# A change to a kernel

A Trainium2 kernel in raw Bass. Each change is traced through the code before it is run; then its result is given, and at the end why.

## The inputs

From the reference program:

~~~python
D_MODEL = 2048
BATCH = 1
SEQ = 256
DEPTH = 1
HEAD_DIM = 128
NSA_HEADS = 8
NSA_KV_HEADS = 2
CMP_LEN = 32
CMP_STRIDE = 16
CMP_HIDDEN = 2 * HEAD_DIM
SEL_BLOCK = 64
SEL_TOP_N = 16
NSA_WINDOW = 512
NSA_Q_CHUNK = 64
SWA_HEADS = 8
SWA_KV_HEADS = 2
SWA_WINDOW = 128
MOBA_HEADS = 8
MOBA_KV_HEADS = 2
MOBA_BLOCK = 256
MOBA_TOP_K = 3
MOBA_Q_CHUNK = 16
BAND_BLOCK = 128
N_BUCKETS = 32
BUCKET_MAX_DIST = 128
TOTAL_HEADS = NSA_HEADS + SWA_HEADS + MOBA_HEADS
N_BRANCHES = 3
MIX_WIDTH = NSA_HEADS * HEAD_DIM
D_FF = 4 * D_MODEL
RMS_EPS = 1e-6
NEG_INF = -1e30
FORCE_SCORE = 1e30
TINY = 1e-30
SPLIT_POINTS = tuple(int(v) for v in np.cumsum(SPLIT_SIZES)[:-1])
D_IN = sum(SPLIT_SIZES)
DEPTH_2 = 2
CHUNK = 64
Q_BLOCK = 128
NORM_EPS = 1e-6
A_HEADS = 8
A_HEAD_DIM = 128
IDX_HEADS = 16
IDX_DIM = 64
TOPK_MAX = 256
POOL_WINDOWS = (2, 4, 8, 16)
POOL_GROUP = 256
POOL_WIDTH = POOL_GROUP * len(POOL_WINDOWS)
C_HEADS = 8
Q_LORA = 512
KV_LORA = 256
QK_NOPE = 128
QK_ROPE = 64
def setup_inputs(seed=0):
    out = dict(first_inputs(seed))
    for name, value in second_inputs(seed + 1).items():
        if name != "x":
            out[name + "_2"] = value
    return out
def setup_inputs(seed=0):
    import zlib
    import numpy as np
    out = dict(_drawn_inputs(seed))
    spreads = {}
    factors = {'swa_sinks': 4.01,
     'norm_mix': 3.519,
     'q_norm_g_2': 8.0,
     'kv_norm_g_2': 4.335,
     'lru_ba_2': 200.0,
     'lru_bx_2': 153.408,
     'lru_conv_b_2': 64.0,
     'lru_wa_2': 35.768,
     'lru_lambda_2': 26.432,
     'lru_conv_w_2': 8.0,
     'lru_wx_2': 8.0}
    for name, (base, spread) in spreads.items():
        noise = np.random.default_rng([zlib.crc32(name.encode()), seed]).standard_normal(out[name].shape)
        drawn = base * np.exp(spread * noise) if base else spread * noise
        out[name] = jnp.asarray(drawn.astype(out[name].dtype))
    for name, factor in factors.items():
        out[name] = (out[name] * factor).astype(out[name].dtype)
    return out
~~~

## The kernel

This version passes the check below. Parts that the changes do not touch are left out, as marked.

~~~python
from contextlib import ExitStack
import numpy as np
import concourse.bass as bass
from concourse import mybir
F32 = mybir.dt.float32
F32R = mybir.dt.float32r
I32 = mybir.dt.int32
ALU = mybir.AluOpType
ACT = mybir.ActivationFunctionType
AX = mybir.AxisListType.X
P = 128
TOK = 256
# ... lines 13 to 18 left out
RING = 8
SPLIT = 4
CHUNK = 1024
A_TAIL = 268
AB_TAIL = 368
BW = 512
NCH = 8
# ... lines 26 to 54 left out
def shape_tables():
# ... lines 56 to 70 left out
    k1, k0 = np.arange(256)[None, :], np.arange(128)[None, :]
    ok = np.concatenate([k1 < ((P + i) // 64 + 1) * 64, k0 < (i // 64 + 1) * 64], 1)
# ... lines 73 to 85 left out
def build_program(nc, d):
    with ExitStack() as ctx:
        def sb(name, shape, dt=F32):
            return ctx.enter_context(nc.sbuf_tensor(name, shape, dt))
        def sem(name):
            return ctx.enter_context(nc.semaphore(name))
        xres = sb("xres", [P, 2, D])
        rows_guard = [nc.sbuf_tensor("l_rows", [P, 2, KT * TOK], F32), nc.sbuf_tensor("m_rows", [P, 2, KT * TOK], F32)]
        l_rows, m_rows = [g.__enter__() for g in rows_guard]
        for g in reversed(rows_guard):
# ... lines 96 to 104 stand in the diff
        cx_guard = [nc.sbuf_tensor("cx_hi", [P, 8, TOK], F32R), nc.sbuf_tensor("cx_lo", [P, 8, TOK], F32R)]
        cx = tuple(g.__enter__() for g in cx_guard)
        for g in reversed(cx_guard):
            g.__exit__(None, None, None)
        late = sb("late", [P, 4096])
        main = sb("main", [P, 11136])
        ps = ctx.enter_context(nc.psum_tensor("ps", [P, 8, 512], F32))
# ... lines 112 to 120 left out
        raw_in = [sem(f"raw_in{i}") for i in range(RING)]
        hi_done, lo_done, chunk_used = sem("hi_done"), sem("lo_done"), sem("chunk_used")
# ... lines 123 to 142 left out
        ST = {n: st[:, 2 * i:2 * i + 2] for i, n in enumerate(
# ... lines 144 to 167 left out
        cst = sb("cst", [P, 48 + 16 + 32 + 240 + 30 + 256 + 8])
# ... lines 169 to 189 left out
        hg = view(late, 2264, 2, 2, 30)
        rel4 = late[:, 2384:2416]
        hgr = main[0:30, T0:T0 + 512]
        cwin = [main[:, T0 + 480 * j:T0 + 480 * (j + 1)] for j in range(4)]
        ch = tuple(m[:, 0:8, :].rearrange("p a b -> p (a b)")[:, 0:1920].rearrange("p (s l c) -> p s l c", s=2, l=32) for m in mh)
        def wait(eng, s, v):
            if not isinstance(v, int) or v > 0:
# ... lines 197 to 232 stand in the diff
                    xl = lhs[1][:, kt, tt * P:(tt + 1) * P]
                    o = out[:, tt, :]
                    nc.tensor.matmul(o, xh, hi[:, j, :], start=first and j == 0, stop=False)
                    nc.tensor.matmul(o, xh, lo[:, j, :], start=False, stop=False)
                    m = nc.tensor.matmul(o, xl, hi[:, j, :], start=False, stop=last and j == len(kts) - 1)
            m.then_inc(chunk_used, 1)
        def mm_block(pe, q, u, par, lhs, k0=0, nch=NCH, kt0=0, w=BW, hook=None, need=None, turns=None,
                     hook_at=1, each=None, turn_at=1):
            if turns is not None:
                turns(0)
            wait(pe, acc_free, u - 1)
            for c in range(nch):
                if turns is not None:
# ... lines 246 to 251 left out
                elif need is not None and c % 2 == 0:
                    pe.wait_ge(need[0], need[1] + c // 2 + 1)
                mm_chunk(pe, q, k0 + c, lhs, (kt0 + 2 * c, kt0 + 2 * c + 1), acc(par, w), c == 0, c == nch - 1, w)
                if c == hook_at and hook is not None:
                    hook()
                if each is not None:
                    each(c)
        def turn(pe, t, rows, ready, n=4):
            pe.wait_ge(*ready)
            wait(pe, lhs_ready, t)
# ... lines 262 to 265 left out
        def turn_hi(act, t, dst, gain=None, n=4):
            act.wait_ge(tp_done, t + 1)
            if gain is None:
                i = nc.scalar.activation(dst[0], tp4, ACT.Copy)
            else:
                for j in range(n):
                    i = nc.scalar.activation(dst[0][:, j, :], tp4[:, j, :], ACT.Copy, scale=gain[:, j:j + 1])
# ... lines 273 to 275 left out
        def turn_lo(dve, t, dst, gain=None, n=4):
            if gain is None or n < 4:
                dve.wait_ge(thi_done, t + 1)
            if gain is None:
# ... lines 280 to 306 left out
        def units_a():
            us = []
            for h in range(HEADS):
# ... lines 310 to 312 left out
                for b, (kc, vcol) in enumerate(((1536, 1792), (2048, 2304))):
# ... lines 314 to 329 left out
        def pe_attend(pe, us, n0, e0, g0, T, between=None):
            for i in range(len(us) + 4):
                if i < len(us) and (us[i].new_q or us[i].new_k):
                    u, e = us[i], e0 + turned_by(us, i) - 1
                    wait(pe, at_qk, e + 1 - len(T["bt"]))
                    src = [(j, a) for j, a in enumerate(u.q) if u.new_q] + [(2 + j, a) for j, a in enumerate(u.k) if u.new_k]
# ... lines 336 to 339 left out
                if 0 <= j < len(us):
# ... lines 341 to 343 left out
                    wait(pe, at_l, n + 1 - len(T["bs"]))
                    sc = ps[:, bank(T, "bs", n), :]
                    w1, w0 = u.w
                    for o, tt, w in ((sc[:, 0:w1], 1, w1), (sc[:, w1:w1 + w0], 0, w0)):
                        m = nc.tensor.matmul(o, qs[:, tt * P:(tt + 1) * P], kt[:, 0:w], start=True, stop=u.rope is None)
                        if u.rope is not None:
# ... lines 350 to 352 left out
                if 0 <= j < len(us):
                    u, n = us[j], n0 + j
                    pe.wait_ge(at_p, n + 1)
                    wait(pe, at_ptc, n + 1 - len(T["bp"]))
# ... lines 357 to 364 left out
                if 0 <= j < len(us):
# ... lines 366 to 368 left out
                    if u.first:
                        wait(pe, at_o, g + 1 - len(T["bo"]))
# ... lines 371 to 377 left out
        def act_attend(act, us, n0, e0, g0, T, between=None):
            ends = [j for j, u in enumerate(us) if u.last]
            for i in range(len(us) + out_lag(T)):
# ... lines 381 to 393 left out
                if i < len(us) and (us[i].new_q or us[i].new_k):
# ... lines 395 to 397 left out
                    wait(act, at_s, n0 + (before[-1] if before else 0))
# ... lines 399 to 403 left out
                if 0 <= j < len(us) and us[j].last:
                    u, g = us[j], g0 + ends.index(j)
                    act.wait_ge(at_pv, n0 + j + 1)
                    nc.scalar.activation(u.out[0], ps[:, bank(T, "bo", g), 0:TOK], ACT.Copy).then_inc(at_ohi, 1)
        def dve_attend(dve, us, n0, g0, T, chain, between=None):
            ends = [j for j, u in enumerate(us) if u.last]
            for i in range(len(us) + out_lag(T)):
# ... lines 411 to 426 left out
                if 0 <= j < len(us):
# ... lines 428 to 431 left out
                    wait(dve, at_pt, n - 2)
# ... lines 433 to 437 left out
                    if u.sink is not None:
# ... lines 439 to 441 left out
                if between is not None:
                    between(i)
                j = i - 3
                if 0 <= j < len(us):
                    u, n = us[j], n0 + j
                    dve.wait_ge(at_pt, n + 1)
                    wait(dve, at_pv, n - 1)
# ... lines 449 to 457 left out
        def pool_attend(pool, us, n0, T):
            for j, u in enumerate(us):
# ... lines 460 to 496 left out
        pos_i, pos_f, freq_sb = sb("pos_i", [P, 2], I32), main[:, 10688:10690], main[:, 10690:10722]
# ... lines 498 to 511 left out
        O2, O4, O6 = 2, 4, 6
        UP_CHUNKS = (2, 4, 6, 7, 8, 9, 10)
        Q_AB, Q_ABO, Q_F0, Q_CD, Q_UP, Q_CDO, Q_F1 = 68, 79, 83, 107, 113, 114, 118
# ... lines 515 to 531 left out
        AB_BLOCKS = [(AB_KI + AB_TAIL * j, AB_TAIL) for j in range(3)] + [(AB_QI + BW * j, BW) for j in range(2)]
        AB_BLOCKS += [(BW * j, BW) for j in range(6)]
        AB_POOL = 5
        CD_BLOCKS = ((832, 512), (1344, 512), (1856, 512), (2368, 512), (0, 512), (512, 320))
        CD_LRU = 4
        A_BLOCKS = ((1024, BW), (0, BW), (512, BW), (1536, BW), (2048, A_TAIL), (2048 + A_TAIL, A_TAIL))
        BOTH, LAST = "ASASASASASASASA", "AAASAAASAA"
        A_ORDER = [(b, c) for b in (0, 1) for c in range(NCH)]
        for b, plan in ((2, BOTH), (3, BOTH), (4, LAST)):
# ... lines 541 to 546 stand in the diff
        AMID_A, AMID_B, AMID_C = (4, 1, 32), (36, 1, 48), (4, 2, 24)
        OUT_ORDER = [(b, 1) for b in (1, 2, 3)] + [(0, 1), (0, 0)] + [(b, 0) for b in (1, 2, 3)]
        OUT_PARTS, OUT_ENDS = 12, (20, 24, 28, 32)
        AMID_OUT = (0, 1, OUT_PARTS)
        def amid(plan, i):
            return min(plan[2], plan[0] + plan[1] * (i + 1))
        def split_to(plan, i):
            return amid(plan, i - 1) + SPLIT
        block = ctx.enter_context(nc.Block())
        @block.sync
        def _(sp):
            def load_x(j):
                sp.dma_start(xres[:, :, BW * j:BW * (j + 1)],
                             d["x"][:, BW * j:BW * (j + 1)].rearrange("(t p) n -> p t n", p=P)).then_inc(x_in[j], 16)
            sp.dma_start(ident[:], d["ident"]).then_inc(head_in, 16)
            load_x(0)
            sp.dma_start(pk[:], d["pack"]).then_inc(head_in, 16)
            c, w = A_BLOCKS[0]
            for k in range(NCH):
                load_block(sp, 0, wi, 2 * P * k, c, width=w, nch=1, k0=k)
                if k < 3:
                    load_x(k + 1)
            for k in range(NCH, len(A_ORDER)):
                b, c = A_ORDER[k]
                if b is None:
                    rows = d["cmp_w1"][c // NCH][4 * P * (c % NCH):4 * P * (c % NCH + 1), :]
                    load_chunk(sp, 0, k, rows.rearrange("(k p) n -> p k n", p=P))
                else:
                    col, w = A_BLOCKS[b]
                    load_block(sp, 0, wi, 2 * P * c, col, width=w, nch=1, k0=k)
            for b in range(6):
                load_block(sp, Q_B + b, wi, 0, A_COLS + GATE_COLS + BW * b)
            for m in range(3):
                with sp.Fori(1, 3) as i:
                    q = Q_M + 6 * m - 3 + 3 * i
                    for e in range(2):
                        load_block(sp, q, wi, 0, MERGE0 + D * m + BW * (e - 2) + 2 * BW * i, k0=12 * e)
                        load_block(sp, q, d["w_branch"][m], 0, BW * (e - 2) + 2 * BW * i, nch=4, k0=12 * e + 8)
            for b in range(4):
                load_block(sp, Q_O + b, d["w_out"], 0, BW * b)
            with sp.Fori(0, 4) as g:
                for b in range(4):
                    load_block(sp, Q_MLP + b + 8 * g, d["w_mlp_in"], 0, BW * b + D * g)
                w_down = d["w_mlp_out"][bass.ds(D * g, D), :]
                for b in range(4):
                    load_block(sp, Q_MLP + 4 + b + 8 * g, w_down, 0, BW * b)
            wab = d["ab_w_in"]
            for b, (c, w) in enumerate(AB_BLOCKS):
                o = 0 if b < AB_POOL else O2
                if b == AB_POOL:
                    for x in range(2):
                        load_chunk(sp, Q_AB + b, x, d["pool_w"][BW * x:BW * (x + 1), :].rearrange("(k p) n -> p k n", p=P))
                    load_block(sp, Q_AB + b, wab, 0, c, width=w, k0=o, nch=6)
                    for x in range(2):
                        sp.wait_ge(pool_pe, x + 1)
                        load_block(sp, Q_AB + b, wab, 256 * (6 + x), c, width=w, k0=o + 6 + x, nch=1)
                else:
                    load_block(sp, Q_AB + b, wab, 0, c, width=w, k0=o)
            def load_out(q, o, w):
                for n, (b, h) in enumerate(OUT_ORDER):
                    load_block(sp, q, w, 1024 * h, BW * b, k0=o + 4 * n, nch=4)
            def load_ffn(q, o, layer):
                up, down = d["ffn_up"][layer], d["ffn_down"][layer]
                for g in range(2):
                    with sp.Fori(0, 4) as j:
                        load_block(sp, q + 12 * g + 2 * j, up, 0, D * g + BW * j, k0=o)
                        load_block(sp, q + 12 * g + 1 + 2 * j, up, 0, FF2 + D * g + BW * j, k0=o)
                    for b in range(4):
                        load_block(sp, q + 12 * g + 8 + b, down, D * g, BW * b, k0=o)
            load_out(Q_ABO, O2, d["ab_w_out"])
            load_ffn(Q_F0, O2, 0)
            wcd = d["cd_w_in"]
            for b, (c, w) in enumerate(CD_BLOCKS):
                if b == CD_LRU:
                    for x, name in enumerate(("lru_wa", "lru_wx")):
                        load_chunk(sp, Q_CD + b, O2 + x, d[name].rearrange("(n p) c -> p n c", p=P))
                    load_block(sp, Q_CD + b, wcd, 0, c, width=w, k0=O4, nch=6)
                    for x in range(2):
                        sp.wait_ge(lru_pe, 2 * x + 2)
                        load_block(sp, Q_CD + b, wcd, 256 * (6 + x), c, width=w, k0=O4 + 6 + x, nch=1)
                else:
                    load_block(sp, Q_CD + b, wcd, 0, c, width=w, k0=O2 if b < CD_LRU else O4)
            for c in range(6):
                load_chunk(sp, Q_UP, O4 + c, d["w_q_up"][:, 256 * c:256 * (c + 1)].rearrange("(k p) n -> p k n", p=P))
            for c in range(4):
                load_chunk(sp, Q_UP, O4 + 6 + c, d["w_kv_up"][:, BW * c:BW * (c + 1)].rearrange("(k p) n -> p k n", p=P))
            load_out(Q_CDO, O6, d["cd_w_out"])
            load_ffn(Q_F1, O6, 1)
            for b in range(4):
                sp.wait_ge(out_ready, b + 1)
                sp.dma_start(d["out"][:, BW * b:BW * (b + 1)].rearrange("(t p) n -> p t n", p=P),
                             xres[:, :, BW * b:BW * (b + 1)]).then_inc(out_st, 16)
            sp.wait_ge(out_st, 64)
        @block.gpsimd
        def _(pool):
# ... lines 642 to 671 left out
            pool.sem_inc(merged, 1)
# ... lines 673 to 681 left out
            pool.wait_ge(chunk_used, 8 * Q_O)
# ... lines 683 to 726 left out
        def _(pe):
            pe.wait_ge(head_in, 32)
            def turn_x(j):
                turn(pe, j, xres[:, :, BW * j:BW * (j + 1)], (x_in[j], 16))
            mm_block(pe, 0, 0, 0, lh, need=(lhs_ready, 0), turns=turn_x, turn_at=0)
            def turn_cmp():
                turn(pe, T_CMP, zA[:, :, 1024:1536], (acc_free, 1))
            mm_block(pe, 1, 1, 1, lh, hook=turn_cmp)
            def cmp_chunk(n, k):
                s, c = n // NCH, n % NCH
# ... lines 737 to 744 stand in the diff
                    nc.tensor.matmul(o, ch[0][:, s, l, :], whi[:, j, :], start=l == 0, stop=False)
                    nc.tensor.matmul(o, ch[0][:, s, l, :], wlo[:, j, :], start=False, stop=False)
                    m = nc.tensor.matmul(o, ch[1][:, s, l, :], whi[:, j, :], start=False, stop=l == CMP_LEN - 1)
                m.then_inc(chunk_used, 1)
            for k in range(2 * NCH, A_END[4]):
                b, c = A_ORDER[k]
                if b is None:
                    cmp_chunk(c, k)
                else:
                    if c == 0:
                        pe.wait_ge(acc_free, b - 1)
                    w = A_BLOCKS[b][1]
                    mm_chunk(pe, 0, k, lh, (2 * c, 2 * c + 1), acc(b % 2, w), c == 0, c == NCH - 1, w)
                if (b, c) == (3, NCH - 1):
# ... lines 759 to 782 left out
            mm_block(pe, 7, 5, 1, lh, w=A_BLOCKS[5][1], each=cmp_end)
# ... lines 784 to 807 left out
            for n in (2, 3):
                mm_block(pe, Q_M + 3, U_M + 2 * n, 0, lh, k0=12 * (n - 2))
                mm_block(pe, Q_M + 3, U_M + 2 * n + 1, 1, mh, k0=12 * (n - 2) + 8, nch=4)
            with pe.Fori(0, 2) as i:
                for e in range(2):
                    q, u = Q_M + 6 + 3 * i, U_M + 8 + 2 * e + 4 * i
                    mm_block(pe, q, u, 0, lh, k0=12 * e)
                    mm_block(pe, q, u + 1, 1, mh, k0=12 * e + 8, nch=4, kt0=8)
            for n in range(4):
# ... lines 817 to 821 left out
                mm_block(pe, q, u, 0, lh, k0=12 * (n % 2), hook=hook)
                if n == 0:
                    pe.wait_ge(at_o, G_END)
                mm_block(pe, q, u + 1, 1, cx, k0=12 * (n % 2) + 8, nch=4)
# ... lines 826 to 856 left out
            def pool_product(b):
                pe.wait_ge(pool_dve, 1 + 3 * b)
                pe.wait_ge(raw_in[b], 16 * (Q_AB + AB_POOL + 1))
# ... lines 860 to 862 left out
                for j in range(4):
# ... lines 864 to 868 left out
                    if (b, j) == (0, 0):
                        m.then_inc(chunk_used, 2)
                m.then_inc(pool_pe, 1)
            def index_step(p):
# ... lines 873 to 879 left out
                if p < IDX_HEADS // 2:
                    wait(pe, ix_q, p)
# ... lines 882 to 884 left out
                if p > 0:
                    pe.wait_ge(ix_q, p + 1)
                    for e in range(2):
                        h = 2 * (p - 1) + e
                        wait(pe, ix_r, h - 1)
# ... lines 890 to 893 left out
            for b, (c, w) in enumerate(AB_BLOCKS):
# ... lines 895 to 906 left out
                if b == AB_POOL:
                    pe.wait_ge(lo_done, 8 * (Q_AB + b) + 2)
# ... lines 909 to 933 left out
            def ffn(q, o, u, t, x_t, h):
                for g in range(2):
                    def pair(j, first=False):
# ... lines 937 to 940 left out
                        mm_block(pe, q + 12 * g + 2 * j, u + 12 * g + 2 * j, 0 if u % 2 == 0 else 1, lh, k0=o,
                                 need=(lhs_ready, x_t) if first and g == 0 else None, hook=None if first else before,
                                 turns=new_x(x_t) if first and g == 0 else None)
                        mm_block(pe, q + 12 * g + 2 * j + 1, u + 12 * g + 2 * j + 1, 1 if u % 2 == 0 else 0, lh, k0=o, hook=mine)
# ... lines 945 to 947 left out
                    for b in range(4):
                        def last():
                            turn(pe, t + 8 * g + 7, hid2, (acc_free, u + 12 * g + 8))
                        mm_block(pe, q + 12 * g + 8 + b, u + 12 * g + 8 + b, (u + b) % 2, mh, k0=o,
                                 need=(hid_ready, h + 4 * g) if b == 0 else None, hook=last if b == 0 else None)
            mixer_out(Q_ABO, O2, U_ABO, (pool_dve, 6), ud, N_D, E_D, G_D)
            ffn(Q_F0, O2, U_F0, T_F0, T_ABX, 0)
            def lru_round(n):
                if n == 0:
                    pe.wait_ge(lo_done, 8 * (Q_CD + CD_LRU) + O2 + 2)
# ... lines 958 to 962 left out
                pe.wait_ge(raw_in[O2 + x], 16 * (Q_CD + CD_LRU + 1))
                lw = raw[:, O2 + x, :].rearrange("p (n c) -> p n c", n=LRU_T)
                for j in range(4):
                    t = 4 * (n % 2) + j
                    m = nc.tensor.matmul(pool_out[:, j, :], lw[:, t, :], xc[:, t, :], start=True, stop=True)
                    if (n, j) == (0, 0):
                        m.then_inc(chunk_used, 2)
                m.then_inc(lru_pe, 1)
            for b, (c, w) in enumerate(CD_BLOCKS):
                def each(c, b=b):
                    if (b, c) == (CD_LRU, 0):
# ... lines 974 to 977 left out
                    if b == CD_LRU and c in (3, 4):
# ... lines 979 to 981 left out
                if b == CD_LRU:
                    lru_round(0)
                mm_block(pe, Q_CD + b, U_CD + b, (U_CD + b) % 2, lh, k0=O2 if b < CD_LRU else O4, w=w,
# ... lines 985 to 987 left out
            for c in range(6):
                u = U_UP + c // 2
                pe.wait_ge(acc_free, u - 1)
                mm_chunk(pe, Q_UP, O4 + c, mh, (8, 9, 10, 11), ps[:, 2 * (u % 2):2 * (u % 2) + 2, 256 * (c % 2):256 * (c % 2 + 1)], True, True, 256)
            for c in range(4):
                u = U_UP + 3 + c
                pe.wait_ge(acc_free, u - 1)
                mm_chunk(pe, Q_UP, O4 + 6 + c, mh, (12, 13), acc(u % 2), True, True)
# ... lines 996 to 1003 left out
        def _(act):
            aseq = [0]
            def squares(rows, col, sums):
                for tt in range(2):
                    wait(act, squares_done, aseq[0] - 1)
# ... lines 1009 to 1014 left out
            def scaled(b, u, used, dst, scale, par, w=BW, func=ACT.Copy):
                act.wait_ge(chunk_used, used)
# ... lines 1017 to 1020 left out
            for j in range(4):
                turn_hi(act, j, tiles(lh, 4 * j), gains("norm_mix")[:, 4 * j:4 * j + 4])
                split_hi(act, 0, (2 * j, 2 * j + 1))
                if j == 1:
                    squares(xres[:, :, 0:BW], 0, ssp)
                if j > 0:
                    squares(xres[:, :, BW * j:BW * (j + 1)], j, ssp)
            root(0, ST["root"], ST["mean"])
            act.wait_ge(stat_v, 2)
# ... lines 1030 to 1060 stand in the diff
                nc.scalar.activation(zA[:, tt, A_COLS - n:A_COLS], acc(1, n)[:, tt, :], ACT.Copy, scale=ST["rstd"][:, tt:tt + 1])
            for tt in range(2):
                i = nc.scalar.activation(gsb[:, 1 - tt, :], ps[:, 2 + tt, n:A_TAIL], ACT.Sigmoid, scale=ST["rstd"][:, tt:tt + 1])
            i.then_inc(acc_free, 1)
            def bc_amid(plan, i):
                done, before = amid(plan, i - 1), amid(plan, i - 2)
                if i > 0 and done // 8 > before // 8:
# ... lines 1068 to 1070 left out
                split_hi(act, Q_B, range(SPLIT if i == 0 else split_to(plan, i - 1), split_to(plan, i)))
            act_attend(act, ua, 0, 0, 0, TA, lambda i: bc_amid(AMID_A, i))
            scaled(0, U_C, 8 * Q_C + 8, lambda tt: zC[:, tt, 0:BW], ST["rstd"], 0)
            split_hi(act, Q_B, range(split_to(AMID_A, len(ua) + 3), AMID_B[0] + SPLIT))
# ... lines 1075 to 1078 left out
            def merge_amid(i):
# ... lines 1080 to 1083 left out
                split_hi(act, Q_M, range(SPLIT if i == 0 else split_to(AMID_C, i - 1), split_to(AMID_C, i)))
            act_attend(act, uc, N_C, E_C, G_C, TA, merge_amid)
            split_hi(act, Q_M, (28, 29))
            def gate_unit(q, e, u):
                split_hi(act, q, range(12 * e + 6, 12 * e + 12))
                act.wait_ge(acc_free, u)
                scaled(0, u, 8 * q + 12 * e + 8, lambda tt: sg[:, tt, :], ST["rstd"], 0, func=ACT.Sigmoid)
                split_hi(act, q, range(12 * e + 12, 12 * e + 18))
            for n in (2, 3):
                split_hi(act, Q_M, range(12 * n + 6, 12 * n + 12))
                gate_block(n)
                split_hi(act, Q_M, range(12 * n + 12, 12 * n + 18))
# ... lines 1096 to 1101 left out
            for b in range(4):
                split_hi(act, Q_O + b, range(6, 12))
                act.wait_ge(acc_free, U_O + b + 1)
                squares(xres[:, :, BW * b:BW * (b + 1)], b, ssp)
                split_hi(act, Q_O + b, (12, 13))
# ... lines 1107 to 1109 left out
            def mlp_group(q, u, t, last=False):
                for b in range(4):
                    split_hi(act, q + b, range(6, 12))
                    wait(act, tp_done, t + b)
                    scaled(b, u + b, 8 * (q + b) + 8, lambda tt: hid[:, tt, :], ST["rstd"], b % 2, func=ACT.Relu)
                    split_hi(act, q + b, (12, 13))
                    turn_hi(act, t + b, tiles(mh, 4 * b))
                for b in range(4):
                    split_hi(act, q + 4 + b, range(6, 12))
# ... lines 1119 to 1121 left out
                    split_hi(act, q + 4 + b, (12, 13))
# ... lines 1123 to 1131 left out
            def pool_in(b):
                act.wait_ge(pool_seq, 1)
                act.wait_ge(tp_done, T_PU + b + 1)
                wait(act, pool_pe, b)
                nc.scalar.activation(pu[:, :, PAD:], tp4, ACT.Copy).then_inc(thi_done, 1)
            def pool_hi(b):
                act.wait_ge(pool_dve, 2 + 3 * b)
                nc.scalar.activation(mh[0][:, 8 + 4 * b:12 + 4 * b, :], pb[:, :, PAD:], ACT.Copy).then_inc(pool_act, 1)
            def index_step(p):
                if p == 0:
                    act.wait_ge(ix_t, 1)
                    nc.scalar.activation(kiT, ps[:, 5, 0:TOK], ACT.Copy).then_inc(ix_q, 1)
                if p < IDX_HEADS // 2:
                    act.wait_ge(ix_t, p + 2)
                    wait(act, ix_s, 2 * (p - 1))
                    nc.scalar.activation(TD["qk"][p % 2][:, 0:TOK], ps[:, 4 + p % 2, 0:TOK], ACT.Copy).then_inc(ix_q, 1)
                if p > 0:
                    for e in range(2):
                        h = 2 * (p - 1) + e
                        act.wait_ge(ix_s, h + 1)
                        wait(act, ix_d, h - 1)
                        nc.scalar.activation(relu_h[e], ps[:, 6 + e, 0:384], ACT.Relu).then_inc(ix_r, 1)
            for b, (c, w) in enumerate(AB_BLOCKS):
                o, q = (0 if b < AB_POOL else O2), Q_AB + b
                if b == AB_POOL:
                    pool_in(1)
                    pool_hi(0)
                    split_hi(act, q, (6, 7))
                if b == AB_POOL + 2:
                    index_step(8)
                for x in range(6):
                    if b == AB_POOL + 1:
# ... lines 1164 to 1166 left out
                    split_hi(act, q, (o + 6 + x,))
                scaled(0, 0, 8 * q + o + 8, lambda tt: zab[:, tt, c:c + w], ST["rstd12"], b % 2, w=w)
                if b < 10:
                    for x in range(2):
                        if b == AB_POOL + 1:
                            index_step(6 + x)
                        split_hi(act, q, (o + 12 + x,))
                if b == 3:
                    pool_in(0)
            def mixer_out(q, o, u, us, n, e, g, k, t, gain):
                act_attend(act, us, n, e, g, TD, lambda i: split_hi(
# ... lines 1178 to 1194 left out
            def ffn(q, o, u, t, c0, layer, end):
                act.wait_ge(gain_in, 16 * (4 + 4 * layer))
                for g in range(2):
                    for j in range(4):
                        for val in range(2):
# ... lines 1200 to 1203 left out
                            wait(act, tp_done, tn)
# ... lines 1205 to 1210 left out
                            if not val:
                                wait(act, hid_ready, 8 * layer + 4 * g + j)
# ... lines 1213 to 1218 left out
                            if val:
                                n = (cn + 1) // 2
                                act.wait_ge(conv_ready, n)
                                nc.scalar.activation(mh[0][:, 4 * j:4 * j + 4, :], cg, ACT.Copy).then_inc(hid_hi, 1)
# ... lines 1223 to 1251 left out
            def turned_in(b):
                act.wait_ge(tp_done, T_CD + b + 1)
                if b < 2:
                    nc.scalar.activation(xin[:, 4 * b:4 * b + 4, 3:], tp4, ACT.Copy).then_inc(thi_done, 1)
                else:
                    nc.scalar.activation(gy[:, 4 * b - 8:4 * b - 4, :], tp4, ACT.Gelu_apprx_tanh).then_inc(thi_done, 1)
            for b, (c, w) in enumerate(CD_BLOCKS):
                q, o = Q_CD + b, O2 if b < CD_LRU else O4
                if b == CD_LRU:
                    for x in range(2):
                        lru_gates(x)
                        split_hi(act, q, (o + 4 + x,))
                for x in range(2 if b == 0 else 0, 6):
                    if b == CD_LRU and x == 1:
# ... lines 1266 to 1268 left out
                    if b == CD_LRU and x == 4:
                        lru_exp()
                    if b == CD_LRU + 1 and x == 0:
                        lru_tanh()
                    if b == CD_LRU + 1 and x == 5:
# ... lines 1274 to 1276 left out
                    split_hi(act, q, (o + 6 + x,))
                    if x == 2 and 0 < b < CD_LRU:
# ... lines 1279 to 1284 left out
                if b < 5:
                    split_hi(act, q, (o + 12, o + 13))
# ... lines 1287 to 1295 left out
            for j, n in enumerate(UP_CHUNKS):
                split_hi(act, Q_UP, range(O4 + 4 + (UP_CHUNKS[j - 1] if j else 0), O4 + 4 + n))
                z, c = (zq, BW * j) if j < 3 else (zkv, BW * (j - 3))
                scaled(0, 0, 8 * Q_UP + O4 + n, lambda tt: z[:, tt, c:c + BW], ST["rq"] if j < 3 else ST["rkv"], (U_UP + j) % 2)
            act.wait_ge(lru_v, 3)
            nc.scalar.activation(mh[0][:, 8:16, :], xc, ACT.Copy).then_inc(lru_a, 1)
            act.wait_ge(tp_done, T_QR + 1)
            nc.scalar.activation(krT, tp4[:, 0, :], ACT.Copy).then_inc(thi_done, 1)
            act.wait_ge(tp_done, T_QR + 2)
            nc.scalar.activation(qrT, tp4, ACT.Copy).then_inc(thi_done, 1)
# ... lines 1306 to 1309 left out
        def _(dve):
# ... lines 1311 to 1315 left out
            def mean_square(n, out, sums, width=D):
                dve.wait_ge(squares_done, n)
                chain(nc.vector.tensor_reduce(out, sums, AX, ALU.add))
                nc.vector.tensor_scalar(out, out, 1.0 / width, EPS, ALU.mult, ALU.add).then_inc(stat_v, 1)
# ... lines 1320 to 1344 left out
                    s = slice(N_CMP * (x % 2), N_CMP * (x % 2 + 1))
                    i = nc.vector.tensor_tensor(ch[1][:, x // 2, :, s], cwin[x].rearrange("p (l c) -> p l c", l=CMP_LEN),
                                                ch[0][:, x // 2, :, s].bitcast(F32), ALU.subtract)
                i.then_inc(lhs_ready, 1)
            dve.wait_ge(head_in, 32)
            for j in range(4):
                turn_lo(dve, j, tiles(lh, 4 * j), gains("norm_mix")[:, 4 * j:4 * j + 4])
# ... lines 1352 to 1365 stand in the diff
            chain(nc.vector.tensor_tensor(sp_z, sp_z, sp_e, ALU.mult))
            chain(nc.vector.tensor_tensor(sp_e, sp_z, sp_z, ALU.mult))
            chain(nc.vector.tensor_scalar(sp_t, sp_e, 1.0 / 15, None, ALU.mult))
            for n in (13, 11, 9, 7, 5, 3):
                chain(nc.vector.scalar_tensor_tensor(sp_t, sp_t, 1.0 / n, sp_e, ALU.add, ALU.mult))
# ... lines 1371 to 1383 stand in the diff
            dve.wait_ge(tb_in, BIAS_IN)
            def bc_amid(plan, i):
                split_lo(dve, Q_B, range(SPLIT if i == 0 else split_to(plan, i - 1), split_to(plan, i)))
            dve_attend(dve, ua, 0, 0, TA, chain, lambda i: bc_amid(AMID_A, i))
            split_lo(dve, Q_B, range(split_to(AMID_A, len(ua) + 3), AMID_B[0] + SPLIT))
            dve.wait_ge(tb_in, 2 * BIAS_IN)
# ... lines 1390 to 1392 left out
            def branch_block(n):
                dve.wait_ge(chunk_used, 8 * Q_M + 12 * n + 12)
                dve.wait_ge(acc_free, U_M + 2 * n + 1)
                nc.vector.tensor_tensor(mix[n], mix[n], acc(0 if n < 2 else 1), ALU.mult).then_inc(acc_free, 1)
            def merge_amid(i):
# ... lines 1398 to 1401 left out
                split_lo(dve, Q_M, range(SPLIT if i == 0 else split_to(AMID_C, i - 1), split_to(AMID_C, i)))
            dve_attend(dve, uc, N_C, G_C, TA, chain, merge_amid)
            split_lo(dve, Q_M, (28, 29))
            for n in (2, 3):
                split_lo(dve, Q_M, range(12 * n + 6, 12 * n + 16))
                branch_block(n)
                split_lo(dve, Q_M, (12 * n + 16, 12 * n + 17))
            def branch_unit(q, e, u, dst, merges=None):
                split_lo(dve, q, range(12 * e + 6, 12 * e + 16))
                dve.wait_ge(chunk_used, 8 * q + 12 * e + 12)
                dve.wait_ge(acc_free, u)
                if merges is not None:
                    wait(dve, merged, merges)
                nc.vector.tensor_tensor(dst, sg, acc(1), ALU.mult).then_inc(acc_free, 1)
                split_lo(dve, q, (12 * e + 16, 12 * e + 17))
# ... lines 1417 to 1422 left out
            def add_x(q, u, b):
                dve.wait_ge(chunk_used, 8 * q + 8)
# ... lines 1425 to 1427 left out
            for b in range(4):
                split_lo(dve, Q_O + b, range(6, 12))
                add_x(Q_O + b, U_O + b, b)
                split_lo(dve, Q_O + b, (12, 13))
# ... lines 1432 to 1435 left out
            def mlp_group(q, u, t, last=False):
                for b in range(4):
                    split_lo(dve, q + b, range(6, 12))
                    dve.wait_ge(acc_free, u + b + 1)
                    nc.vector.tensor_tensor(hid, hid, hid, ALU.mult).then_inc(rows_ready, 1)
                    split_lo(dve, q + b, (12, 13))
                    turn_lo(dve, t + b, tiles(mh, 4 * b))
                for b in range(4):
                    split_lo(dve, q + 4 + b, range(6, 12))
                    add_x(q + 4 + b, u + 4 + b, b)
                    split_lo(dve, q + 4 + b, (12, 13))
# ... lines 1447 to 1462 left out
            split_lo(dve, Q_AB, range(6, 14))
# ... lines 1464 to 1483 left out
            def pool_sums(b):
                dve.wait_ge(aux_in, 16)
                dve.wait_ge(thi_done, T_PU + b + 1)
                dve.sem_inc(lhs_ready, 1)
# ... lines 1488 to 1509 left out
            def index_step(p):
                for h in range(max(2 * p - 2, 0), 2 * p):
                    dve.wait_ge(ix_r, h + 1)
                    wait(dve, ix_d, h)
# ... lines 1514 to 1557 left out
            def store_m(used, u, par, b, add):
                dve.wait_ge(chunk_used, used)
# ... lines 1560 to 1586 left out
            def mixer_out(q, o, u, us, n, g, parts):
                def out_amid(i):
                    done = amid(AMID_OUT, i - 1)
                    if i > 0 and done % 4 == 0 and done > amid(AMID_OUT, i - 2):
                        dve.wait_ge(chunk_used, 8 * q + o + done)
# ... lines 1592 to 1596 left out
                for b, end in enumerate(OUT_ENDS):
                    split_lo(dve, q, range(o + at, o + end + SPLIT))
                    at = end + SPLIT
                    dve.wait_ge(chunk_used, 8 * q + o + end)
# ... lines 1601 to 1672 left out
            for b in range(6):
# ... lines 1674 to 1676 left out
                for x in range(2 if b == 0 else 0, 8 if b < 5 else 6):
                    split_lo(dve, q, (o + 6 + x,))
                    if x == 2 and 0 < b < 5:
                        dve.wait_ge(thi_done, T_CD + b)
                        dve.sem_inc(lhs_ready, 1)
# ... lines 1682 to 1722 left out
            k1, k2 = zc[:, :, 768:800], zc[:, :, 800:832]
# ... lines 1724 to 1738 left out
            for n in range(2):
                dve.wait_ge(thi_done, T_QR + n + 1)
                dve.sem_inc(lhs_ready, 1)
# ... lines 1742 to 1791 left out
~~~

## The check

Each version is built for the chip and then run in the instruction-level simulator with its race detector on. The run must end, and the outputs must be finite and agree with the reference within bounds. A version can fail by a data race, a semaphore race, a deadlock, NaN or inf, wrong values, a read of memory that it has not written, or a refusal by the build. The simulator fills memory that was never written with NaN and refuses most reads of bytes that still belong to an earlier tile.

## Change 1, to the kernel above

~~~diff
--- before.py
+++ after.py
@@ -96,9 +96,11 @@
             g.__exit__(None, None, None)
         lh = (sb("l_hi", [P, KT, TOK], F32R), sb("l_lo", [P, KT, TOK], F32R))
         mh = (sb("m_hi", [P, KT, TOK], F32R), sb("m_lo", [P, KT, TOK], F32R))
-        raw = sb("raw", [P, RING, CHUNK])
-        w_hi = sb("w_hi", [P, SPLIT, CHUNK], F32R)
-        w_lo = sb("w_lo", [P, SPLIT, CHUNK], F32R)
+        raw_guard = nc.sbuf_tensor("raw", [P, RING, CHUNK], F32)
+        raw = raw_guard.__enter__()
+        raw_guard.__exit__(None, None, None)
+        w_lo = sb("w_lo", [P, RING, CHUNK], F32R)
+        w_hi = sb("w_hi", [P, RING, CHUNK], F32R)
         ident = sb("ident_sb", [P, P])
         pk = sb("pk_sb", [P, PACK_N])
         st = sb("stats", [P, 128])
@@ -197,36 +199,38 @@
                 eng.wait_ge(s, v)
         def load_chunk(sp, q, k, src):
             n, w = src.shape[1], src.shape[2]
-            wait(sp, lo_done, 8 * q + k - RING + 1)
+            wait(sp, chunk_used, 8 * q + k - RING + 1)
             sp.dma_start(raw[:, k % RING, 0:n * w].rearrange("p (a b) -> p a b", a=n), src).then_inc(raw_in[k % RING], 16)
         def load_block(sp, q, w, row0, col, width=BW, nch=NCH, k0=0, kt=2):
             for c in range(nch):
                 rows = w[row0 + P * kt * c:row0 + P * kt * (c + 1), :]
                 src = rows[:, bass.ds(col, width)]
                 load_chunk(sp, q, k0 + c, src.rearrange("(k p) n -> p k n", p=P))
-        def split_hi(act, q, ks, n=CHUNK):
+        def width(q, k):
+            return WIDTH.get(8 * q + k, CHUNK) if isinstance(q, int) else CHUNK
+        def split_hi(act, q, ks):
             for k in ks:
+                n = width(q, k)
                 wait(act, raw_in[k % RING], 16 * (q + k // RING + 1))
-                wait(act, chunk_used, 8 * q + k - SPLIT + 1)
-                nc.scalar.activation(w_hi[:, k % SPLIT, 0:n], raw[:, k % RING, 0:n], ACT.Copy).then_inc(hi_done, 1)
-        def split_lo(dve, q, ks, n=CHUNK):
+                if n == 0:
+                    act.wait_ge(hi_done, 8 * q + k)
+                    act.sem_inc(hi_done, 1)
+                    continue
+                nc.scalar.activation(w_hi[:, k % RING, 0:n], raw[:, k % RING, 0:n], ACT.Copy).then_inc(hi_done, 1)
+        def split_lo(dve, q, ks):
             for k in ks:
+                n = width(q, k)
                 dve.wait_ge(hi_done, 8 * q + k + 1)
-                nc.vector.tensor_tensor(w_lo[:, k % SPLIT, 0:n], raw[:, k % RING, 0:n], w_hi[:, k % SPLIT, 0:n].bitcast(F32),
+                if n == 0:
+                    dve.wait_ge(lo_done, 8 * q + k)
+                    dve.sem_inc(lo_done, 1)
+                    continue
+                nc.vector.tensor_tensor(w_lo[:, k % RING, 0:n], raw[:, k % RING, 0:n], w_hi[:, k % RING, 0:n].bitcast(F32),
                                         ALU.subtract).then_inc(lo_done, 1)
-        def a_width(k):
-            b, c = A_ORDER[k] if k < len(A_ORDER) else (0, 0)
-            return CHUNK if b is None else 2 * A_BLOCKS[b][1]
-        def split_hi_a(act, k0, k1):
-            for k in range(k0, k1):
-                split_hi(act, 0, (k,), a_width(k))
-        def split_lo_a(dve, k0, k1):
-            for k in range(k0, k1):
-                split_lo(dve, 0, (k,), a_width(k))
         def mm_chunk(pe, q, k, lhs, kts, out, first, last, w=BW):
             pe.wait_ge(lo_done, 8 * q + k + 1)
-            hi = w_hi[:, k % SPLIT, 0:len(kts) * w].rearrange("p (a b) -> p a b", b=w)
-            lo = w_lo[:, k % SPLIT, 0:len(kts) * w].rearrange("p (a b) -> p a b", b=w)
+            hi = w_hi[:, k % RING, 0:len(kts) * w].rearrange("p (a b) -> p a b", b=w)
+            lo = w_lo[:, k % RING, 0:len(kts) * w].rearrange("p (a b) -> p a b", b=w)
             for j, kt in enumerate(kts):
                 for tt in range(2):
                     xh = lhs[0][:, kt, tt * P:(tt + 1) * P]
@@ -541,6 +545,11 @@
             s0 = sum(n is None for n, _ in A_ORDER)
             A_ORDER += [(b, plan[:i].count("A")) if kind == "A" else (None, s0 + plan[:i].count("S")) for i, kind in enumerate(plan)]
         A_ORDER += [(5, c) for c in range(NCH)]
+        WIDTH = {k: 2 * A_BLOCKS[b][1] for k, (b, c) in enumerate(A_ORDER) if b is not None}
+        WIDTH.update({8 * Q_AB + 8 * b + c: 2 * AB_TAIL for b in range(3) for c in range(NCH)})
+        WIDTH.update({8 * (Q_CD + 5) + O4 + c: 2 * CD_BLOCKS[5][1] for c in range(NCH)})
+        WIDTH.update({8 * (Q_AB + AB_POOL) + x: 0 for x in range(2)})
+        WIDTH.update({8 * (Q_CD + CD_LRU) + O2 + x: 0 for x in range(2)})
         A_END = [A_ORDER.index((b, NCH - 1)) + 1 for b in range(6)]
         CMP_END = A_ORDER.index((None, 15)) + 1
         assert len(A_ORDER) == 8 * Q_B
@@ -737,8 +746,8 @@
                 if n == 0:
                     pe.wait_ge(lhs_ready, T_CMP + 1)
                 pe.wait_ge(lo_done, k + 1)
-                whi = w_hi[:, k % SPLIT, :].rearrange("p (a b) -> p a b", a=4)
-                wlo = w_lo[:, k % SPLIT, :].rearrange("p (a b) -> p a b", a=4)
+                whi = w_hi[:, k % RING, :].rearrange("p (a b) -> p a b", a=4)
+                wlo = w_lo[:, k % RING, :].rearrange("p (a b) -> p a b", a=4)
                 o = ps[0:30, 4 + s, 0:256]
                 for j in range(4):
                     l = 4 * c + j
@@ -1030,31 +1039,31 @@
             def rows_a(b):
                 c, w = A_BLOCKS[b]
                 scaled(b, b, A_END[b], lambda tt: zA[:, tt, c:c + w], ST["rstd"], b % 2, w=w)
-            split_hi_a(act, 8, A_END[0] + SPLIT)
+            split_hi(act, 0, range(8, A_END[0] + SPLIT))
             rows_a(0)
-            split_hi_a(act, A_END[0] + SPLIT, A_END[1])
+            split_hi(act, 0, range(A_END[0] + SPLIT, A_END[1]))
             act.wait_ge(cw_ready, 1)
             for x in range(4):
                 i = nc.scalar.activation(ch[0][:, x // 2, :, N_CMP * (x % 2):N_CMP * (x % 2 + 1)],
                                          cwin[x].rearrange("p (l c) -> p l c", l=CMP_LEN), ACT.Copy)
             i.then_inc(thi_done, 1)
-            split_hi_a(act, A_END[1], A_END[1] + SPLIT)
+            split_hi(act, 0, range(A_END[1], A_END[1] + SPLIT))
             rows_a(1)
-            split_hi_a(act, A_END[1] + SPLIT, A_END[1] + SPLIT + 2)
+            split_hi(act, 0, range(A_END[1] + SPLIT, A_END[1] + SPLIT + 2))
             act.wait_ge(sp_v, 1)
             nc.scalar.activation(sp_e, sp_t, ACT.Exp).then_inc(sp_a, 1)
-            split_hi_a(act, A_END[1] + SPLIT + 2, A_END[2] + SPLIT)
+            split_hi(act, 0, range(A_END[1] + SPLIT + 2, A_END[2] + SPLIT))
             rows_a(2)
-            split_hi_a(act, A_END[2] + SPLIT, A_END[3] + SPLIT)
+            split_hi(act, 0, range(A_END[2] + SPLIT, A_END[3] + SPLIT))
             rows_a(3)
-            split_hi_a(act, A_END[3] + SPLIT, A_END[4] + SPLIT)
+            split_hi(act, 0, range(A_END[3] + SPLIT, A_END[4] + SPLIT))
             rows_a(4)
             act.wait_ge(chunk_used, CMP_END)
             nc.scalar.activation(hgr.rearrange("p (s h) -> p s h", s=2), ps[0:30, 4:6, 0:256], ACT.Gelu_apprx_tanh).then_inc(cmp_gelu, 1)
-            split_hi_a(act, A_END[4] + SPLIT, A_END[4] + SPLIT + 2)
+            split_hi(act, 0, range(A_END[4] + SPLIT, A_END[4] + SPLIT + 2))
             act.wait_ge(cmp_pe, 1)
             nc.scalar.activation(hg.rearrange("p a b c -> p (a b c)"), ps[:, 4, 0:120], ACT.Copy).then_inc(cmp_gelu, 1)
-            split_hi_a(act, A_END[4] + SPLIT + 2, A_END[5] + SPLIT)
+            split_hi(act, 0, range(A_END[4] + SPLIT + 2, A_END[5] + SPLIT))
             act.wait_ge(chunk_used, A_END[5])
             n = A_TAIL - GATE_COLS
             for tt in range(2):
@@ -1352,14 +1361,14 @@
                 split_lo(dve, 0, (2 * j, 2 * j + 1))
             mean_square(8, ST["mean"], ssp)
             inverse(0, ST["rstd"], ST["root"])
-            split_lo_a(dve, 8, A_END[0] + SPLIT + 2)
+            split_lo(dve, 0, range(8, A_END[0] + SPLIT + 2))
             dve.wait_ge(small_in, 16 * N_SMALL)
             windows()
-            split_lo_a(dve, A_END[0] + SPLIT + 2, A_END[1])
+            split_lo(dve, 0, range(A_END[0] + SPLIT + 2, A_END[1]))
             windows_lo()
-            split_lo_a(dve, A_END[1], A_END[1] + SPLIT)
+            split_lo(dve, 0, range(A_END[1], A_END[1] + SPLIT))
             softplus_in()
-            split_lo_a(dve, A_END[1] + SPLIT, A_END[2])
+            split_lo(dve, 0, range(A_END[1] + SPLIT, A_END[2]))
             dve.wait_ge(sp_a, 1)
             chain(nc.vector.tensor_scalar(sp_t, sp_e, 2.0, None, ALU.add))
             chain(nc.vector.reciprocal(sp_z, sp_t))
@@ -1371,13 +1380,13 @@
             chain(nc.vector.scalar_tensor_tensor(sp_t, sp_t, 1.0, sp_z, ALU.add, ALU.mult))
             chain(nc.vector.scalar_tensor_tensor(sp_t, sp_t, 2.0, sp_m, ALU.mult, ALU.add))
             nc.vector.tensor_scalar(decay, sp_t, -8.0, None, ALU.mult)
-            split_lo_a(dve, A_END[2], A_END[3] + SPLIT + 2)
+            split_lo(dve, 0, range(A_END[2], A_END[3] + SPLIT + 2))
             bias_rows()
-            split_lo_a(dve, A_END[3] + SPLIT + 2, A_END[5] + 2)
+            split_lo(dve, 0, range(A_END[3] + SPLIT + 2, A_END[5] + 2))
             dve.wait_ge(cmp_pe, 2)
             nc.vector.tensor_copy(kct, ps[:, 5, 0:30])
             nc.vector.tensor_copy(vc[0:N_CMP, :, :], ps[0:N_CMP, 6:8, 0:P]).then_inc(cmp_done, 1)
-            split_lo_a(dve, A_END[5] + 2, A_END[5] + SPLIT)
+            split_lo(dve, 0, range(A_END[5] + 2, A_END[5] + SPLIT))
             dve.wait_ge(acc_free, 6)
             nc.vector.tensor_tensor(gcm, gsb.rearrange("p s (h b) -> p s h b", b=3)[:, :, :, 0],
                                     ccon[:, 30:32].unsqueeze(2).to_broadcast([P, 2, 8]), ALU.mult)
~~~

### Trace

1. The diff, hunk by hunk.
 - Allocation: `raw` is opened and closed at once. `w_lo` and then `w_hi` follow, each [P, RING, CHUNK] instead of [P, SPLIT, CHUNK].
 - `load_chunk`: the wait moves from `lo_done` to `chunk_used`.
 - `split_hi`/`split_lo`: the `n` argument goes. `width(q, k)` replaces it, width 0 becomes a bare `sem_inc`, slots are `k % RING`, and the ACT wait on `chunk_used` is gone. `split_hi_a`/`split_lo_a`/`a_width` go.
 - `mm_chunk` and `cmp_chunk`: slots modulo RING.
 - `WIDTH`: a table keyed by global chunk number.
 - ACT and DVE call sites: `split_*_a(e, a, b)` becomes `split_*(e, 0, range(a, b))`.

2. Space and placement. Before: raw 8·1024·4 = 32 KiB, plus w_hi and w_lo at 16 KiB each, 64 KiB in all. After: w_lo 32 KiB, w_hi 32 KiB, again 64 KiB if `w_lo` falls on the released bytes of `raw`. `raw_guard.__exit__` comes just before `w_lo = sb(...)` of equal size, so the two share an address, slot for slot; this is the idiom of `rows_guard` before `lh`. The code from here on must therefore treat raw[s] and w_lo[s] as one buffer. No growth.

3. In-place subtraction. `nc.vector.tensor_tensor(w_lo[k%RING], raw[k%RING], w_hi[...].bitcast(F32), SUB)` writes exactly the bytes of its first input. Does a half-split access order spoil this? The Trainium skill's VectorE page says `tensor_tensor` has no two-port mode, and the overlap there that goes wrong is a partial one. Here element i replaces element i. Both inputs start at partition 0, so the quadrant hang does not arise. The output is F32R, as the matmul operand was before. Legal, and in order.

4. Slot reuse, ordinary chunks. First trip: chunks 0 to 7 load without a wait (8q+k-7 ≤ 0 for k ≤ 6; k = 7 needs `chunk_used` ≥ 0, which `wait` skips). Chunk 8 needs `chunk_used` ≥ 1. That increment hangs on the last matmul of chunk 0, which stood behind `lo_done` ≥ 1, which stood behind `hi_done` ≥ 1. So ACT's read of raw[0], DVE's in-place write and PE's reads of w_hi[0] and w_lo[0] all precede the new DMA. Middle trip: chunk 100 (slot 4) needs `chunk_used` ≥ 93, that is chunk 92 finished, also slot 4.

5. Does ACT's write of w_hi[0] for chunk 8 still follow PE's read for chunk 0, with its own wait removed? ACT waits `raw_in[0]` ≥ 32; the second DMA of that slot was issued only after SP saw `chunk_used` ≥ 1. The chain PE → SP → DMA → ACT is closed by `wait(sp, chunk_used, 8 * q + k - RING + 1)`. Only one DMA per slot semaphore is in flight, so the full count of 16 means landed.

6. Pool weights. `load_chunk(sp, Q_AB + b, x, d["pool_w"]...)` puts chunks 8·73+0 and +1 (584, 585) into slots 0 and 1; `pool_product` multiplies from `raw`. A split now would destroy them, since w_lo lies there. Are they skipped? ACT reaches them in block 4 (q = 72, o = 0) as k = 8, 9: 8·72+8 = 584, and `WIDTH` has 8·(68+5)+x = 584, 585 → 0. The key is a global number, so the differing q does not matter, and q is a Python int. DVE's split uses the same expression. Both skip.

7. Counts there. `act.wait_ge(hi_done, 584)` then `sem_inc` gives 585; the next, 586. Could the sequencer's increment overtake an earlier activation's? The preceding wait asks that all 584 have arrived, so no. DVE does the same with `lo_done`, and PE's `wait_ge(lo_done, 8*(Q_AB+b)+2)` = 586 is met. PE then adds 2 to `chunk_used` at product (0,0), giving 586.

8. Reload of those slots. That 2 comes at product (0,0), before raw[1] has been read: is slot 1 overwritten early? Chunk k = 9 of q = 73 needs `chunk_used` ≥ 586, but the line before is `sp.wait_ge(pool_pe, x + 1)`, with `pool_pe` 2 attached to the last matmul of product 1. Slot 0 waits `pool_pe` ≥ 1. SP is in order, so later loads stay behind. Closed.

9. LRU weights. Chunks 8·(107+4)+2, +3 = 890, 891, slots 2 and 3; `WIDTH` key 8·(Q_CD+CD_LRU)+O2+x = 890, 891. Blocks before it use k0 = 2, so block 3 ends at 8·110+9 = 889, contiguous. The six chunks from k = 4 to 9 fill 892 to 897, slots 4 to 7, 0, 1. The reload of slots 2, 3 (k = 10, 11) follows `wait_ge(lru_pe, 2*x+2)`. The same closure holds.

10. Narrow widths. A blocks: `A_ORDER` is complete when the comprehension runs, and chunks with b None fall to CHUNK, where cmp loads fill 1024. Tail: 2·268 = 536. AB blocks 0 to 2: 736 at 8·(68+b)+c, k0 = 0. CD block 5: 640 at 8·112+4+c, matching k0 = O4. `mm_chunk` reads len(kts)·w: 536, 736, 640. No read passes the split width. Inside `Fori`, q is no int and CHUNK is taken. Nothing unwritten.

11. Deadlock. Could a load now held back to eight chunks starve anyone? The old `split_hi` demanded `chunk_used` ≥ 8q+k-3 before splitting chunk k; the new load demands only ≥ 8q+k-7. Every split is thus blocked no longer than before. Direct waits on `raw_in` by PE for 584, 585, 890, 891 need only chunks eight back, which the same PE queue has finished or finishes first. `load_x` sits among k < 3, before any wait. No cycle.

12. Lost side knowledge. The removed ACT wait also told ACT that chunk k-4 was done; now it knows only k-8. Does a later ACT write rest on that? `scaled` waits `chunk_used` itself; `turn_hi` waits `tp_done`, set by transposes behind PE's earlier matmuls; `hgr` waits CMP_END; the copy of `xc` into mh[0][:, 8:16] follows the scaled at O4+10, after PE's last read of mh 8 to 13; `turn_hi` into mh in `mlp_group` follows scaled at 8(q+b)+8. DVE's `add_x`, `branch_block` and `store_m` wait `chunk_used` too. Some ffn, mixer and DVE lines are left out, so this is not settled for them.

13. Names. `width` beside `load_block`'s parameter of the same name is a mere local shadow. `Q_AB`, `O4`, `AB_POOL`, `CD_LRU` are bound before `WIDTH`. Printed callers pass no `n` any more.

14. Weighing. No printed line gives a fault. The riskiest new access is the in-place w_lo over raw where PE multiplies raw directly; the zero entries of `WIDTH` and the waits on `pool_pe` and `lru_pe` close it. What remains is an ordering in left-out lines that leaned on the dropped ACT wait, a possible race. The forecast is a pass.

Verdict before the run: it passes the check (chance of passing: 83 in 100).

### Result

The version passed the check. It also gave the right result on a Trainium2 chip.

## Why change 1 passed

A near version failed with a semaphore race:

~~~text
SemaphoreRace: Activation (I-19092) increments semaphore 108:hi_done from 584 to 585 and is not ordered after DVE (I-23168)'s wait for it >= 578, which can be met by Activation (I-19072) (incremented it to 578) and also by this update: on hardware the wait may pass after either.
~~~

From that version to this one:

~~~diff
--- before.py
+++ after.py
@@ -214,4 +214,5 @@
                 wait(act, raw_in[k % RING], 16 * (q + k // RING + 1))
                 if n == 0:
+                    act.wait_ge(hi_done, 8 * q + k)
                     act.sem_inc(hi_done, 1)
                     continue
@@ -222,4 +223,5 @@
                 dve.wait_ge(hi_done, 8 * q + k + 1)
                 if n == 0:
+                    dve.wait_ge(lo_done, 8 * q + k)
                     dve.sem_inc(lo_done, 1)
                     continue
~~~

The easiest place to break is the bare increment for chunks of width 0. `split_hi` ends an ordinary chunk with `.then_inc(hi_done, 1)` on the activation, so the count rises at completion. For the pool weights, chunks 584 and 585, it runs `act.sem_inc(hi_done, 1)`, a sequencer step. By the Trainium skill's PSUM page, such an increment waits only for earlier instructions to be dispatched, not completed.

The line that keeps it right is `act.wait_ge(hi_done, 8 * q + k)`: at chunk 584 (q = 72, k = 8) it asks for 584 first. The near version lacked it. Its message names the step from 584 to 585 as unordered after DVE's wait for at least 578, which an activation should meet. On hardware the bare step could stand in for an unfinished activation. DVE would then subtract a stale `w_hi` and write `w_lo`, which stands on `raw`; that consequence is not run. The near diff adds a twin line for `lo_done`; its race is likely, but the message does not name it.

Skipping the split matters because the LRU products multiply from `raw` directly; the operand lines of `pool_product` are left out, but its wait on `raw_in` implies the same. The zero entries of `WIDTH` keep those slots whole. The reload waits for `pool_pe` or `lru_pe`, and ordinary slots for `wait(sp, chunk_used, 8 * q + k - RING + 1)`.

The trace in hindsight. Step 7 decided it: it asked whether the sequencer's increment could overtake an earlier activation's and closed that with the wait for 584, the very line the near version lacked. Steps 4, 5, 8 and 9 close slot reuse, and their numbers recount: 93 for chunk 100, 586 for k = 9 of q = 73, 890 and 891 for the LRU weights.

Step 12 rested partly on left-out ffn, mixer and DVE lines, and its `tp_done` claim on the left-out body of `turn`. The pass settles that doubt for the simulator's race detector; the chip run shows a right result, not the absence of every race. The shared address in step 2 is inferred from the allocation idiom.

To carry over. When a change replaces a completion increment on an engine instruction by a bare sequencer increment on the same semaphore, check that the bare increment is ordered after each consumer's wait that does not count it, or after the increments which that wait counts, for instance because the queue first waits until the semaphore holds every earlier count. If neither holds, a consumer's wait can be met by the wrong increment.
